# A change to a kernel

A Trainium2 kernel in raw Bass. Each change is traced through the code before it is run; then its result is given, and at the end why.

## The inputs

From the reference program:

~~~python
D_MODEL = 1024
BATCH = 1
SEQ = 256
DEPTH = 2
GRID_W = 64
MEM_LEN = 256
HEAD_DIM = 64
DA_HEADS = 4
DA_VDIM = 2 * HEAD_DIM
DA_QK = DA_HEADS * 2 * HEAD_DIM
DA_V = DA_HEADS * DA_VDIM
Q_BLOCK = 128
NA_HEADS = 8
NA_W = NA_HEADS * HEAD_DIM
NA_WIN_ROWS = 8
NA_WIN_COLS = 16
NA_QCOLS = 16
NA_KCOLS = 32
SC_W = 512
SC_K = 3
N_BRANCH = 3
BRANCH_W = 512
IN_SPLITS = (DA_QK, DA_QK, DA_V, NA_W, NA_W, NA_W, SC_W, SC_W, SC_W, N_BRANCH * D_MODEL)
IN_COLS = 7680
XA_HEADS = 4
XA_DIM = D_MODEL // XA_HEADS
D_FF = 2816
FFN_K = 3
ROPE_THETA = 10000.0
LN_EPS = 1e-5
D_MIX = D_MODEL
POOL_WIDTH = D_MIX // 4
POOL_WINDOWS = (2, 4, 8, 16)
POOL_GROUP = POOL_WIDTH // len(POOL_WINDOWS)
MOBA_WIDTH = D_MIX // 4
MOBA_HEADS = MOBA_WIDTH // HEAD_DIM
MOBA_BLOCK = 256
MOBA_TOPK = 3
MOBA_QCHUNK = 32
DIL_WIDTH = D_MIX // 4
DIL_HEADS = DIL_WIDTH // HEAD_DIM
DILATIONS = ((128, 1), (512, 4), (2048, 16))
CONV_WIDTH = D_MIX - POOL_WIDTH - MOBA_WIDTH - DIL_WIDTH
CONV_KERNEL = 31
def setup_inputs(seed=0):
    out = dict(first_inputs(seed))
    for name, value in second_inputs(seed + 1).items():
        if name != "x":
            out[name + "_2"] = value
    return out
def setup_inputs(seed=0):
    import zlib
    import numpy as np
    out = dict(_drawn_inputs(seed))
    spreads = {}
    factors = {'lam_q1': 6.622,
     'lam_q2': 4.96,
     'lam_k2': 7.276,
     'subln_g': 24.818,
     'rpb': 38.629,
     'ffn_conv_b': 8.0,
     'conv_b_2': 6.724,
     'conv_ln_b_2': 8.0}
    for name, (base, spread) in spreads.items():
        noise = np.random.default_rng([zlib.crc32(name.encode()), seed]).standard_normal(out[name].shape)
        drawn = base * np.exp(spread * noise) if base else spread * noise
        out[name] = __import__('jax').numpy.asarray(drawn.astype(out[name].dtype))
    for name, factor in factors.items():
        out[name] = (out[name] * factor).astype(out[name].dtype)
    return out
~~~

## The kernel

This version passes the check below. Parts that the changes do not touch are left out, as marked.

~~~python
import math
from contextlib import ExitStack
import numpy as np
import concourse.bass as bass
from concourse import mybir
P = 128
S = 256
D = 1024
KT = D // P
NB = KT // 2
DEPTH = 2
FF = 2816
FG = FF // 256
CH = 2048
RING = 3
LN_EPS, RMS_EPS = 1e-5, 1e-6
ALPHA = (2.0 * DEPTH) ** 0.25
TAPS = 31
TAP_PARTS = 5
TAP_RING = 3
DVE_TAPS = 10
LNS = 3
TURN = (6.28125, 2029 / 2.0 ** 20, 2 * math.pi - 6.28125 - 2029 / 2.0 ** 20)
PI32 = 3.1415925
F32 = mybir.dt.float32
F32R = mybir.dt.float32r
ALU = mybir.AluOpType
ACT = mybir.ActivationFunctionType
AX = mybir.AxisListType.X
# ... lines 30 to 51 left out
class Signal:
    def __init__(self, sem, steps):
        self.sem = sem
        self.value = {k: n + 1 for n, k in enumerate(steps)}
    def at(self, key):
        return self.value[key]
class Bank:
    def __init__(self):
        self.reader = None
    def claim(self, pe, signal, key):
        if self.reader is not None:
            pe.wait_ge(self.reader[0].sem, self.reader[0].at(self.reader[1]))
        self.reader = (signal, key)
def plan():
    chunks, heads, steps = [], [], {}
    def add(kind, role, l, j=0, **more):
        chunks.append(dict(kind=kind, role=role, l=l, j=j, c=len(chunks), **more))
        return len(chunks) - 1
    def at(pos, *step):
        steps.setdefault(pos, []).append(step)
    norm = 0
    for l in range(DEPTH):
        base = len(chunks)
        todo = {}
        def at(pos, *step):
            todo.setdefault(pos, []).append(step)
        def head(kind, j, pos, last):
            h = dict(kind=kind, l=l, j=j, n=len(heads))
            heads.append(h)
            at(pos, "scores", h)
            at(pos + 1, "turn", h)
            at(pos + 2, "mix", h)
            if last:
                at(pos + 3, "back", h)
# ... lines 86 to 114 left out
        where = {}
# ... lines 116 to 140 left out
        for pos, some in todo.items():
# ... lines 142 to 144 left out
    for l in range(DEPTH, 2 * DEPTH):
        for f in range(2):
# ... lines 147 to 163 left out
            def at(pos, *step):
                todo.setdefault(pos, []).append(step)
            def head(kind, j, pos):
                h = dict(kind=kind, l=l, j=j, n=len(heads))
                heads.append(h)
                at(pos, "scores", h)
                at(pos + 1, "turn", h)
                at(pos + 2, "mix", h)
                if j % 2:
                    at(pos + 3, "back", h)
# ... lines 174 to 188 left out
            for j in range(4):
                head("dil", j, base + 8 + j // 2)
            for n in range(TAP_PARTS):
                at(base + 3 + n, "taps", l, n)
            at(base + 3 + TAP_PARTS, "csquare", l)
            at(base + 9, "cstats", l)
            at(base + 10, "cspread", l)
            order = dict(rot=1, cstats=2, cspread=2, pool=2, back=3, mix=4, turn=5, scores=6, poolw=7, taps=8,
# ... lines 197 to 203 left out
def kernel_program(nc, xT, memT, consts, consts2, pos, par1, par2, bias, W, out):
    chunks, products, heads, steps, LAST = plan()
    END1 = 3 * DEPTH
    ctx = ExitStack()
    with ctx:
        def sb(name, shape, dt=F32, where=ctx):
            return where.enter_context(nc.sbuf_tensor(name, shape, dt))
        def sem(name):
            return ctx.enter_context(nc.semaphore(name))
# ... lines 213 to 228 left out
        rstdb = sb("rstdb", [P, S])
        rraw = sb("rraw", [P, 2, 512])
# ... lines 231 to 246 left out
        qr = sb("qr", [P, 4, S], where=att)
        kr = sb("kr", [P, 4, S], where=att)
# ... lines 249 to 279 left out
        oh = sb("oh", [P, KT, S], F32R, oxs)
        ol = sb("ol", [P, KT, S], F32R, oxs)
        oxs.close()
        conv = ExitStack()
        taprod = sb("taprod", [P, TAP_RING, 2, S], where=conv)
        tapsum = sb("tapsum", [P, 2, S], where=conv)
        conv.close()
        ff = ExitStack()
        fu = sb("fu", [P, 2, 512], where=ff)
        fgp = sb("fgp", [P, 2, 2, S + 2], where=ff)
# ... lines 290 to 295 left out
        cc = sb("cc", [P, NC2], where=ff)
        cs2 = sb("cs2", [P, 2, S], where=ff)
        angle = sb("angle", [P, 2, S], where=ff)
        posf = sb("posf", [P, S], where=ff)
        posi = sb("posi", [P, S], mybir.dt.int32, ff)
        q2 = sb("q2", [P, 2, 2, S], where=ff)
        k2 = sb("k2", [P, 2, 2, S], where=ff)
# ... lines 303 to 305 left out
        hpad = sb("hpad", [P, 2, S + TAPS - 1], where=ff)
        sgm = sb("sgm", [P, 512], where=ff)
        yc = sb("yc", [P, 2, S], where=ff)
# ... lines 309 to 313 left out
        accM = ctx.enter_context(nc.psum_tensor("accM", [P, 4, 512], F32))
        scoreP = ctx.enter_context(nc.psum_tensor("scoreP", [P, 2, 512], F32))
        turnP = ctx.enter_context(nc.psum_tensor("turnP", [P, 512], F32))
        outP = ctx.enter_context(nc.psum_tensor("outP", [P, 512], F32))
        def con(name):
            return c0[:, C0[name][0]:C0[name][1]]
        ident = con("ident")
        def col(name, i, n=1, table=P1):
            a = table[name][0] + i
            return par[:, a:a + n]
# ... lines 324 to 326 left out
        banks_of, claims, rot_bank, mix_bank, turn = {}, {}, {}, {}, 0
# ... lines 328 to 351 left out
        def sig(name, keys):
            return Signal(sem(name), keys)
# ... lines 354 to 366 left out
        def await_split(engine, c):
            signal = pool_lo if c in by_pool else split_lo
            engine.wait_ge(signal.sem, signal.at(c))
        used = sig("used", [c["c"] for c in products if "ends" not in c])
        ACT_TAKES = ("dq", "dk", "va", "qb", "kb", "vb", "gb", "gc", "gate", "xk", "xv", "xq", "fu", "fg",
                     "vm", "vd", "up")
        DVE_TAKES = ("hc", "branch", "sg", "su", "qm", "km", "qd", "kd", "cg", "ca")
        act_took = sig("act_took", [c["c"] for c in products if c["role"] in ACT_TAKES])
        dve_took = sig("dve_took", [c["c"] for c in products if c["role"] in DVE_TAKES])
        def finished(c):
            return (obank, (c["ends"], NB - 1)) if "ends" in c else (used, c["c"])
        def await_chunk(engine, c):
            signal, key = finished(c)
            engine.wait_ge(signal.sem, signal.at(key))
        def await_x(engine, n, b):
            if n in ended:
                engine.wait_ge(resid.sem, resid.at((n, b)))
            elif n == 0:
                engine.wait_ge(x_in[b], 16)
            else:
                engine.wait_ge(xnew.sem, xnew.at((END1, b)))
        def gain(n, k):
            if n == END1 + 1:
                return c0[:, C0["first_g"][0] + k:C0["first_g"][0] + k + 1]
            return col("norm_g", ((n - END1 - 1) % 3) * KT + k, 1, P2)
        def taker(c):
            return (act_took if c["role"] in ACT_TAKES else dve_took), c["c"]
# ... lines 394 to 447 left out
        rotated = sig("rotated", stage["rot"])
        roped = sig("roped", stage["rot"])
# ... lines 450 to 464 left out
        f_lo = sig("f_lo", groups)
        L2 = list(range(DEPTH, 2 * DEPTH))
        cg_tanh = sig("cg_tanh", L2)
        hpadded = sig("hpadded", L2)
        far = [(l, i) for l in L2 for i in range(DVE_TAPS, TAPS)]
        tap_made = sig("tap_made", far)
        tap_added = sig("tap_added", [k for k in far if k[1] > DVE_TAPS])
        tapped = sig("tapped", L2)
        c_sq = sig("c_sq", L2)
        c_stats = sig("c_stats", L2)
# ... lines 475 to 491 left out
        tabled = sem("tabled")
# ... lines 493 to 497 left out
        def slot(c):
            return c["p"] % RING
        def layer_of(c):
            return c["l"] % DEPTH
        def unpack(t, c):
            v = t[:, slot(c), :]
            if c["kind"] == "B":
                return v.rearrange("p (k n) -> p k n", k=4)
            if c["kind"] == "O":
                return v.rearrange("p (k n) -> p k n", k=2)
            return v.rearrange("p (k n) -> p k n", k=KT)
        def head_place(kind, j, part):
            if kind in ("diff", "win"):
                return (yh, yl)[part][:, 0, j, :] if kind == "diff" else (yh, yl)[part][:, 1, j // 2, :]
            return (zh, zl)[part][:, (2 if kind == "moba" else 4) + j // 2, :]
        def sum_column(kind, j):
            return 0 if kind == "diff" else 2 * (j % 4)
        def tap_range(part, dve):
            n, first = (DVE_TAPS, 0) if dve else (TAPS - DVE_TAPS, DVE_TAPS)
            size = -(-n // TAP_PARTS)
            return range(first + min(n, part * size), first + min(n, (part + 1) * size))
        def tap(i, m):
            return hpad[:, m, i:i + S], col("conv_w", m * TAPS + i, 1, P2)
        sums, var = small[:, 34:38], small[:, 2:4]
# ... lines 522 to 553 left out
        def _(pool):
            chain = sem("pool_chain")
            links = [0]
            def link(ins):
                links[0] += 1
                ins.then_inc(chain, 1)
                pool.wait_ge(chain, links[0])
            nc.gpsimd.memset(ones[:, :], 1.0).then_inc(set_up, 1)
            nc.gpsimd.memset(mhalf, -0.5).then_inc(set_up, 1)
            pool.wait_ge(set_up, 2)
            pool.dma_start(par[:, 0:NP1], par1[0]).then_inc(par_in, 16)
            def norm(n):
                pool.wait_ge(varied.sem, varied.at(n))
                nc.gpsimd.tensor_tensor(root, var, mhalf, ALU.pow).then_inc(rooted.sem, 1)
                if n in fed and n <= END1:
                    for b in range(1, NB):
                        pool.wait_ge(xhi.sem, xhi.at((n, b)))
                        k = slice(2 * b, 2 * b + 2)
                        nc.gpsimd.tensor_tensor(xl[:, k, :], x[:, k, :], xh[:, k, :].bitcast(F32), ALU.subtract)\
                            .then_inc(xlo1.sem, 1)
                if n == LNS:
                    pool.wait_ge(xnew.sem, xnew.at((n, NB - 1)))
                    pool.dma_start(par[:, 0:NP1], par1[1]).then_inc(par_in, 16)
                if n == END1 - 1:
                    last = by_role["xo", DEPTH - 1][-1]
                    await_chunk(pool, last)
                    pool.dma_start(cc[:, :], consts2).then_inc(cc_in, 16)
                    pool.dma_start(posi[:, :], pos).then_inc(pos_in, 16)
                if n == END1:
                    pool.wait_ge(xnew.sem, xnew.at((n, NB - 1)))
                    pool.dma_start(par[:, 0:NP2], par2[0]).then_inc(par_in, 16)
                if n == END1 + 3:
                    pool.wait_ge(xlo2.sem, xlo2.at((n, NB - 1)))
                    pool.dma_start(par[:, 0:NP2], par2[1]).then_inc(par_in, 16)
            norm(0)
            for c in chunks:
                for name, what, *more in steps.get(c["c"], []):
                    if name == "mix" and what["kind"] == "diff":
                        pool.wait_ge(omean.sem, omean.at(what["n"]))
                        nc.gpsimd.tensor_tensor(ort, oms, mhalf, ALU.pow).then_inc(oroot.sem, 1)
                    if name == "short":
                        pool.wait_ge(short_summed.sem, short_summed.at(what))
                        pool.wait_ge(act_took.sem, act_took.at(by_role["gb", what[0]][what[1]]["c"]))
                        nc.gpsimd.tensor_tensor(cv[:, :, :], cv[:, :, :], gbv[:, :, :], ALU.mult)\
                            .then_inc(yc_sum.sem, 1)
                    if name == "taps":
                        for i in tap_range(*more, False):
                            n = L2.index(what) * (TAPS - DVE_TAPS) + i - DVE_TAPS
                            pool.wait_ge(tap_made.sem, tap_made.at((what, i)))
                            if i > DVE_TAPS + 1:
                                pool.wait_ge(tap_added.sem, tap_added.at((what, i - 1)))
                            ins = None
                            if i > DVE_TAPS:
                                a = taprod[:, (n - 1) % TAP_RING, :, :] if i == DVE_TAPS + 1 else tapsum[:, :, :]
                                ins = nc.gpsimd.tensor_tensor(tapsum[:, :, :], a, taprod[:, n % TAP_RING, :, :], ALU.add)
                                ins.then_inc(tap_added.sem, 1)
                    if name == "cstats":
                        pool.wait_ge(c_var.sem, c_var.at(what))
                        nc.gpsimd.tensor_tensor(croot, cvar, mhalf, ALU.pow).then_inc(c_root.sem, 1)
                if c["c"] + 2 in by_pool:
                    n = c["c"] + 2
                    pool.wait_ge(split_hi.sem, split_hi.at(n))
                    nc.gpsimd.tensor_tensor(wlo[:, slot(chunks[n]), :], raw[:, n % RING, :],
                                            whi[:, slot(chunks[n]), :].bitcast(F32), ALU.subtract)\
# ... lines 618 to 623 left out
        def _(act):
            BEFORE_SPLIT = ("scores", "rot", "back",
                            "mix", "csquare", "yc", "lam", "cstats", "cspread", "pool", "poolw")
            def split(c):
                n = c["c"]
                act.wait_ge(landed[n % RING], 16 * (n // RING + 1))
                if c["kind"] == "M":
                    act.wait_ge(used.sem, used.at(c["after"]))
                    nc.scalar.activation(memh[:, :, :].rearrange("p k s -> p (k s)"), raw[:, n % RING, :],
                                         ACT.Copy).then_inc(split_hi.sem, 1)
                    return
                if c["p"] >= RING:
                    await_chunk(act, products[c["p"] - RING])
                nc.scalar.activation(whi[:, slot(c), :], raw[:, n % RING, :], ACT.Copy).then_inc(split_hi.sem, 1)
            splits = [0]
            def split_at(pos):
                while splits[0] <= min(pos, len(chunks) - 1):
                    splits[0] += 1
                    split(chunks[splits[0] - 1])
            def upper(n, b):
                for k in (2 * b, 2 * b + 1):
                    ins = nc.scalar.activation(xh[:, k, :], x[:, k, :], ACT.Copy, scale=gain(n, k))
                ins.then_inc(xhi.sem, 1)
            def square(n, b):
                if b >= 2:
                    act.wait_ge(summed.sem, summed.at((n, b - 1)))
                nc.scalar.activation(sq[:, b % 2, :], x[:, 2 * b:2 * b + 2, :].rearrange("p k s -> p (k s)"),
                                     ACT.Square).then_inc(squared.sem, 1)
# ... lines 652 to 700 left out
            def copy_out(dst, c, bank_ap):
                act.wait_ge(used.sem, used.at(c["c"]))
                nc.scalar.activation(dst, bank_ap, ACT.Copy).then_inc(act_took.sem, 1)
            def take(c, pos):
# ... lines 705 to 768 left out
                elif r == "cg":
                    act.wait_ge(dve_took.sem, dve_took.at(c["c"]))
                    nc.scalar.activation(sgm[:, :], sgm[:, :], ACT.Tanh, scale=0.5).then_inc(cg_tanh.sem, 1)
                return False
            def hidden(c):
                j = c["j"]
                if (j >= 2):
                    down = by_role["fo" if c["role"] == "fg" else "sd", c["l"]]
                    down = [d for d in down if d.get("f") == c.get("f") and d["j"] == j - 2][0]
                    await_chunk(act, down)
                act.wait_ge(f_prod.sem, f_prod.at(c["c"]))
                nc.scalar.activation(fh[:, j % 2, :, :].rearrange("p m s -> p (m s)"), fp[:, :], ACT.Copy,
                                     scale=0.5).then_inc(f_hi.sem, 1)
            def step(name, what, part=0):
                if name == "yc":
# ... lines 784 to 806 left out
                elif name == "turn":
                    n = what["n"]
                    act.wait_ge(turned.sem, turned.at(n))
                    nc.scalar.activation(eT[:, what["j"] % 2, :, :].rearrange("p a b -> p (a b)"), turnP[:, :],
                                         ACT.Copy).then_inc(turn_kept.sem, 1)
                elif name == "mix" and what["kind"] == "diff":
                    n = what["n"]
# ... lines 814 to 819 left out
                elif name == "back":
# ... lines 821 to 825 left out
                    else:
                        src = outP[:, 0:S]
                        dst = head_place(kind, j, 0)
                        kw = dict(scale=gsub) if kind == "diff" else {}
                    nc.scalar.activation(dst, src, ACT.Copy, **kw).then_inc(back_hi.sem, 1)
                elif name == "trig" and part == 2:
                    act.wait_ge(angled, 1)
                    nc.scalar.activation(cs2[:, :, :], angle[:, :, :], ACT.Sin).then_inc(tabled, 1)
                elif name == "taps":
                    act.wait_ge(hpadded.sem, hpadded.at(what))
                    for i in tap_range(part, False):
                        n = L2.index(what) * (TAPS - DVE_TAPS) + i - DVE_TAPS
                        if n >= TAP_RING:
                            act.wait_ge(tap_added.sem, tap_added.at(far[n - TAP_RING] if far[n - TAP_RING][1] > DVE_TAPS
                                                                         else far[n - TAP_RING + 1]))
                        for m in range(2):
                            src, w = tap(i, m)
                            ins = nc.scalar.activation(taprod[:, n % TAP_RING, m, :], src, ACT.Copy, scale=w)
                        ins.then_inc(tap_made.sem, 1)
                elif name == "csquare":
                    act.wait_ge(tapped.sem, tapped.at(what))
                    nc.scalar.activation(yc2[:, :, :], yc[:, :, :], ACT.Square).then_inc(c_sq.sem, 1)
                elif name == "cspread":
                    act.wait_ge(c_cen.sem, c_cen.at(what))
# ... lines 850 to 854 left out
                    nc.scalar.activation(sgm[:, :], yc2[:, :, :].rearrange("p a b -> p (a b)"), ACT.Tanh,
                                         scale=0.5).then_inc(c_tanh.sem, 1)
                    act.wait_ge(c_act.sem, c_act.at(what))
                    nc.scalar.activation(zh[:, 6:8, :], yc[:, :, :], ACT.Copy, scale=0.5).then_inc(c_hi.sem, 1)
                elif name == "pool":
                    act.wait_ge(pool_done.sem, pool_done.at(what["l"]))
# ... lines 861 to 870 left out
            for c in chunks:
                pos = c["c"]
                split_done = pos > 0 and take(chunks[pos - 1], pos)
                for name, what, *more in sorted(steps.get(pos, []), key=lambda s: s[0] != "taps"):
                    if name not in BEFORE_SPLIT and not split_done:
                        split_at(pos + 2)
                        split_done = True
# ... lines 878 to 882 left out
        def _(pe):
# ... lines 884 to 887 left out
            bank.update({f"acc{i}": b for i, b in enumerate(accB)})
            def mm(dst, a, b, start, stop=True):
                return nc.tensor.matmul(dst, a, b, start=start, stop=stop, skip_group_check=True)
            def norm_stats(n):
# ... lines 892 to 899 left out
                for signal, key, src in ((summed, (n, NB - 2), accq), (squared, (n, NB - 1), sq[:, (NB - 1) % 2, :])):
                    pe.wait_ge(signal.sem, signal.at(key))
                    for h in range(2):
                        ins = mm(outP[:, 0:S], ones[:, :], src[:, h * S:(h + 1) * S], signal is summed and h == 0,
                                 signal is squared and h == 1)
                ins.then_inc(stats.sem, 1)
            def norm_spread(n):
                turnB.claim(pe, *((centred, (n, NB - 1)) if n in lns + [LAST] else (spread_kept, n)))
                pe.wait_ge(diaged.sem, diaged.at(n))
                for t in range(2):
                    ins = mm(turnP[:, t * P:(t + 1) * P], ones[:, :], diag[:, t, 0, :], True)
                ins.then_inc(spread.sem, 1)
                if n in lns:
                    outB.claim(pe, centred, (n, NB - 1))
                    pe.wait_ge(mdiaged.sem, mdiaged.at(n))
                    for t in range(2):
                        ins = mm(outP[:, t * P:(t + 1) * P], ones[:, :], diag[:, t, 1, :], True)
                    ins.then_inc(mspread.sem, 1)
# ... lines 918 to 939 left out
                            pe.wait_ge(xlo.sem, xlo.at((c["norm"], k // 2)))
# ... lines 941 to 1030 left out
                        pe.wait_ge(roped.sem, roped.at(by_role["dk", what["l"]][j // 2]["c"]))
# ... lines 1032 to 1054 left out
                            pe.wait_ge(roped.sem, roped.at(by_role["kd" if i else "km", what["l"]][0]["c"]))
# ... lines 1056 to 1133 left out
            PE_STEPS = ("rot", "back", "mix", "turn", "scores", "pool", "poolw", "cstats", "cspread")
            SPREAD = 8
            pe.wait_ge(set_up, 2)
            def needs(c, name, what):
                if c["role"] == "wo":
                    return (name, what["kind"] if name == "back" else "") in {
                        0: [("poolw", "")], 1: [("back", "moba")], 2: [("back", "dil")], 3: [("cspread", "")]}[c["j"]]
                return c["role"] == "xo" and name == "back" and what["j"] == c["j"]
            hooks = {}
            def hook(c, k, fn):
                hooks.setdefault(c, {}).setdefault(k, []).append(fn)
# ... lines 1145 to 1175 left out
        def _(dve):
            chain = sem("dve_chain")
            links = [0]
            def link(ins):
                links[0] += 1
                ins.then_inc(chain, 1)
                dve.wait_ge(chain, links[0])
            v = nc.vector
            BEFORE_SPLIT = ("scores", "rot", "back",
                            "mix", "turn", "csquare", "yc", "lam", "cstats", "cspread", "pool", "poolw")
            def split(c):
                n = c["c"]
                if n in by_pool:
                    return
                dve.wait_ge(split_hi.sem, split_hi.at(n))
                if c["kind"] == "M":
                    v.tensor_tensor(meml[:, :, :].rearrange("p k s -> p (k s)"), raw[:, n % RING, :],
                                    memh[:, :, :].rearrange("p k s -> p (k s)").bitcast(F32), ALU.subtract)\
                        .then_inc(split_lo.sem, 1)
                    return
                v.tensor_tensor(wlo[:, slot(c), :], raw[:, n % RING, :], whi[:, slot(c), :].bitcast(F32),
                                ALU.subtract).then_inc(split_lo.sem, 1)
            splits = [0]
            def split_at(pos):
                while splits[0] <= min(pos, len(chunks) - 1):
                    splits[0] += 1
                    split(chunks[splits[0] - 1])
            def bank_of_x(b):
                return x[:, 2 * b:2 * b + 2, :]
            def lo_part(n, b):
                dve.wait_ge(xhi.sem, xhi.at((n, b)))
                for k in (2 * b, 2 * b + 1):
                    ins = v.scalar_tensor_tensor(xl[:, k, :], x[:, k, :], gain(n, k), xh[:, k, :].bitcast(F32),
                                                 ALU.mult, ALU.subtract)
                ins.then_inc(xlo2.sem, 1)
# ... lines 1211 to 1213 left out
                def add_squares(b):
                    dve.wait_ge(squared.sem, squared.at((n, b)))
                    if b == 0:
                        return
                    if b > 1:
                        dve.wait_ge(summed.sem, summed.at((n, b - 1)))
                    a = sq[:, 0, :] if b == 1 else accq
                    v.tensor_tensor(accq, a, sq[:, b % 2, :], ALU.add).then_inc(summed.sem, 1)
# ... lines 1222 to 1257 left out
                def c3(b):
                    return cen[:, b % 2, :].rearrange("p (m s) -> p m s", m=2)
                def scale(b):
                    if b >= 2:
                        dve.wait_ge(xnew.sem, xnew.at((n, b - 2)))
                    v.tensor_tensor(c3(b), bank_of_x(b), ra, ALU.mult).then_inc((centred if rms else scaled).sem, 1)
                def shift(b):
                    if b == 0:
                        dve.wait_ge(mspread.sem, mspread.at(n))
                    dve.wait_ge(scaled.sem, scaled.at((n, b)))
                    v.tensor_tensor(c3(b), c3(b), ma, ALU.subtract).then_inc(centred.sem, 1)
# ... lines 1269 to 1286 left out
            def own_tokens(rows, dst, q):
                own = diag[:, :, q, :]
                link(v.tensor_tensor(own, rows.rearrange("p (g s) -> p g s", s=P),
                                     ident.unsqueeze(1).broadcast_to([P, 2, P]), ALU.mult))
                return v.tensor_reduce(dst, own, AX, ALU.add)
            def tiny_stats(inv, centre, sums, msq_, var_, eps, done):
                link(own_tokens(outP[:, 0:S], sums[:, 2:4], 1))
                if centre:
                    link(v.scalar_tensor_tensor(msq_, sums[:, 0:2], inv * inv, sums[:, 0:2], ALU.mult, ALU.mult))
                    link(v.scalar_tensor_tensor(var_, sums[:, 2:4], inv, msq_, ALU.mult, ALU.subtract))
                    v.tensor_scalar(var_, var_, 0.0, eps, ALU.max, ALU.add).then_inc(done, 1)
                else:
                    v.tensor_scalar(var_, sums[:, 2:4], inv, eps, ALU.mult, ALU.add).then_inc(done, 1)
            def diagonals(inv, sums, root_, mroot_, done, mdone):
                for t in range(2):
                    ins = v.tensor_scalar(diag[:, t, 0, :], ident, root_[:, t:t + 1], None, ALU.mult)
                ins.then_inc(done, 1)
                if mdone is None:
                    return
                link(v.scalar_tensor_tensor(mroot_, sums[:, 0:2], inv, root_, ALU.mult, ALU.mult))
                for t in range(2):
                    ins = v.tensor_scalar(diag[:, t, 1, :], ident, mroot_[:, t:t + 1], None, ALU.mult)
                ins.then_inc(mdone, 1)
            def take(c, pos):
# ... lines 1311 to 1321 left out
                if r == "hc":
# ... lines 1323 to 1325 left out
                    dve.wait_ge(act_took.sem, act_took.at(by_role["gc", l][j]["c"]))
                    v.tensor_tensor(pc[:, :, 1:S + 1], gcv[:, :, :], pair, ALU.mult).then_inc(dve_took.sem, 1)
                elif r == "branch":
                    half, b = c["half"], c["b"]
# ... lines 1330 to 1335 left out
                    v.scalar_tensor_tensor(dst[:, :, :].rearrange("p a b -> p (a b)"),
                                           gates[:, b, :, :].rearrange("p a b -> p (a b)"), 1.0, src,
                                           ALU.add, ALU.mult).then_inc(dve_took.sem, 1)
                    if b:
                        dve.wait_ge(dve_took.sem, dve_took.at(c["c"]))
                        ins = v.tensor_tensor(macc[:, :, :], macc[:, :, :], mtmp[:, :, :], ALU.add)
                        if b == 1:
# ... lines 1343 to 1368 left out
                elif r == "sg":
                    if c.get("norm") is not None:
                        keep_spread(c["norm"])
                    v.tensor_tensor(fa[:, :].rearrange("p (m s) -> p m s", m=2), pair,
                                    rstdb[:, :].unsqueeze(1).broadcast_to([P, 2, S]), ALU.mult)\
                        .then_inc(dve_took.sem, 1)
                    dve.wait_ge(dve_took.sem, dve_took.at(c["c"]))
                    split_at(pos + 2)
                    dve.wait_ge(f_tanh.sem, f_tanh.at(c["c"]))
                    link(v.scalar_tensor_tensor(fa[:, :], fth[:, :], 1.0, fa[:, :], ALU.add, ALU.mult))
                    return True
                elif r == "su":
                    v.tensor_tensor(fu[:, 0, :].rearrange("p (m s) -> p m s", m=2), pair,
                                    rstdb[:, :].unsqueeze(1).broadcast_to([P, 2, S]), ALU.mult)\
                        .then_inc(dve_took.sem, 1)
                    dve.wait_ge(dve_took.sem, dve_took.at(c["c"]))
                    v.tensor_tensor(fp[:, :], fu[:, 0, :], fa[:, :], ALU.mult).then_inc(f_prod.sem, 1)
                    split_at(pos + 2)
                    hidden_lo(c)
                    return True
                elif r in ("qm", "km", "qd", "kd", "cg"):
                    if c.get("norm") is not None:
                        keep_spread(c["norm"])
                    dst = sgm[:, :] if r == "cg" else rraw[:, (r[0] == "k") * 1, :]
                    v.tensor_tensor(dst.rearrange("p (m s) -> p m s", m=2), pair,
                                    rstdb[:, :].unsqueeze(1).broadcast_to([P, 2, S]), ALU.mult)\
                        .then_inc(dve_took.sem, 1)
                elif r == "ca":
                    v.tensor_tensor(yc[:, :, :], pair, rstdb[:, :].unsqueeze(1).broadcast_to([P, 2, S]),
                                    ALU.mult).then_inc(dve_took.sem, 1)
                    dve.wait_ge(dve_took.sem, dve_took.at(c["c"]))
                    dve.wait_ge(cg_tanh.sem, cg_tanh.at(l))
                    hp = hpad[:, :, TAPS - 1:]
                    link(v.scalar_tensor_tensor(hp, sgm[:, :].rearrange("p (m s) -> p m s", m=2), 1.0, yc[:, :, :],
                                                ALU.add, ALU.mult))
                    v.tensor_scalar(hp, hp, 0.5, None, ALU.mult).then_inc(hpadded.sem, 1)
                    dve.wait_ge(hpadded.sem, hpadded.at(l))
                return False
            def keep_spread(n):
                dve.wait_ge(spread.sem, spread.at(n))
                v.tensor_copy(rstdb[:, :], turnP[:, 0:S]).then_inc(spread_kept.sem, 1)
                dve.wait_ge(spread_kept.sem, spread_kept.at(n))
            def hidden_lo(c):
                j = c["j"]
                dve.wait_ge(f_hi.sem, f_hi.at(c["c"]))
                v.scalar_tensor_tensor(fl[:, j % 2, :, :].rearrange("p m s -> p (m s)"), fp[:, :], 0.5,
                                       fh[:, j % 2, :, :].rearrange("p m s -> p (m s)").bitcast(F32),
                                       ALU.mult, ALU.subtract).then_inc(f_lo.sem, 1)
            def step(name, what, part=0):
                if name == "short":
                    j = what[1]
                    hc = by_role["hc", what[0]][j]["c"]
                    dve.wait_ge(dve_took.sem, dve_took.at(hc))
                    for i in range(3):
                        for m in range(2):
# ... lines 1424 to 1437 left out
                elif name == "lam":
# ... lines 1439 to 1442 left out
                    link(v.tensor_tensor(p2, q[:, :, 0, :], q[:, :, 1, :], ALU.mult))
                    v.tensor_reduce(lamv, p2, AX, ALU.add).then_inc(lam_sum.sem, 1)
                    dve.wait_ge(lam_exp.sem, lam_exp.at(what))
                    link(v.tensor_tensor(neglam, lame[:, 1:2], lame[:, 0:1], ALU.subtract))
                    link(v.tensor_tensor(neglam, neglam, col("lam_init", 0), ALU.subtract))
                    link(v.tensor_tensor(gsub, col("subln", 0), col("one_minus", 0), ALU.mult))
                elif name == "rot":
                    c = what
                    p2 = c["role"] in ("qm", "km", "qd", "kd")
                    k = c["role"] in ("dk", "km", "kd")
                    if p2:
                        dve.wait_ge(tabled, 1)
                        cos, sin = cs2[:, 0, :], cs2[:, 1, :]
                        dst = (k2 if k else q2)[:, (c["role"][1] == "d") * 1, :, :]
                    else:
                        cos, sin = con("cos1"), con("sin1")
                        dst = (kr if k else qr)[:, 2 * c["j"]:2 * c["j"] + 2, :]
                    rr = rraw[:, k * 1, :].rearrange("p (m s) -> p m s", m=2)
                    dve.wait_ge(rotated.sem, rotated.at(c["c"]))
                    link(v.tensor_tensor(rr, rr, cos.unsqueeze(1).broadcast_to([P, 2, S]), ALU.mult))
                    link(v.tensor_tensor(dst, accM[:, rot_bank[c["c"]], :].rearrange("p (m s) -> p m s", m=2),
                                         sin.unsqueeze(1).broadcast_to([P, 2, S]), ALU.mult))
                    v.tensor_tensor(dst, dst, rr, ALU.add).then_inc(roped.sem, 1)
                elif name == "scores":
                    n, kind, j = what["n"], what["kind"], what["j"]
                    e0 = 0 if kind == "diff" else 2 * (j % 2)
# ... lines 1469 to 1471 left out
                    if kind in ("win", "moba", "dil"):
# ... lines 1473 to 1481 left out
                        dve.wait_ge(biased.sem, biased.at(n))
                        v.tensor_reduce(nm, lg, AX, ALU.max, negate=True).then_inc(maxed.sem, 1)
                    else:
                        src = scoreP[:, :, :].rearrange("p a (t s) -> p (a t) s", t=2) if kind == "diff" else \
# ... lines 1486 to 1535 left out
                elif name == "trig":
                    trig(part)
                elif name == "taps":
                    for i in tap_range(part, True):
                        for m in range(2):
                            src, w = tap(i, m)
                            if i == 0:
                                ins = v.tensor_scalar(yc[:, m, :], src, w, col("conv_b", m, 1, P2), ALU.mult, ALU.add)
                            else:
                                ins = v.scalar_tensor_tensor(yc[:, m, :], src, w, yc[:, m, :], ALU.mult, ALU.add)
                        link(ins)
                elif name == "csquare":
                    dve.wait_ge(tap_added.sem, tap_added.at((what, TAPS - 1)))
                    v.tensor_tensor(yc[:, :, :], yc[:, :, :], tapsum[:, :, :], ALU.add).then_inc(tapped.sem, 1)
                elif name == "cstats":
                    dve.wait_ge(c_stats.sem, c_stats.at(what))
                    own_tokens(outP[:, S:], csums[:, 0:2], 0)
# ... lines 1553 to 1569 left out
                elif name == "poolw":
# ... lines 1571 to 1575 left out
                    ins.then_inc(poolw_lo.sem, 1)
            def trig(part):
                if part == 0:
                    dve.wait_ge(pos_in, 16)
                    dve.wait_ge(cc_in, 16)
                    link(v.tensor_copy(posf[:, :], posi[:, :]))
                    for m in range(2):
                        link(v.memset(hpad[:, m, 0:TAPS - 1], 0.0))
                    link(v.tensor_scalar(posf[:, :], posf[:, :], con("inv2"), None, ALU.mult))
                    return
                whole = 1.5 * 2.0 ** 23
                q, off = ((0, 0.25), (1, 0.0))[part - 1]
                k, a = cs2[:, q, :], angle[:, q, :]
                link(v.tensor_scalar(k, posf[:, :], 1.0 / (2 * math.pi), off, ALU.mult, ALU.add))
                link(v.tensor_scalar(k, k, whole, None, ALU.add))
                link(v.tensor_scalar(k, k, whole, None, ALU.subtract))
                link(v.scalar_tensor_tensor(a, k, -TURN[0], posf[:, :], ALU.mult, ALU.add))
                link(v.scalar_tensor_tensor(a, k, -TURN[1], a, ALU.mult, ALU.add))
                link(v.scalar_tensor_tensor(a, k, -TURN[2], a, ALU.mult, ALU.add))
                link(v.tensor_scalar(a, a, math.pi / 2 if q == 0 else 0.0, PI32, ALU.add, ALU.min))
                ins = v.tensor_scalar(a, a, -PI32, None, ALU.max)
                if q == 0:
                    link(ins)
                    return
                ins.then_inc(angled, 1)
# ... lines 1601 to 1616 left out
def tiles(v):
    v = v.reshape(-1, v.shape[-1] // P, P)
    return v.transpose(2, 0, 1).reshape(P, -1)
def weight_chunks(i, products):
    w = np.empty((len(products), P, CH), np.float32)
    at = {"dq": 0, "dk": 512, "va": 1024, "qb": 1536, "kb": 2048, "vb": 2560, "gb": 3072, "gc": 3584, "hc": 4096}
# ... lines 1623 to 1653 left out
    for name, key in (("xT", "x"), ("memT", "mem")):
# ... lines 1655 to 1686 left out
        lam = np.concatenate([i[k][l] for k in ("lam_q1", "lam_k1", "lam_q2", "lam_k2")])
# ... lines 1688 to 1692 left out
        conv = i["conv_w_2"][l].reshape(TAPS, 2, P).transpose(2, 1, 0).reshape(P, 2 * TAPS)
# ... lines 1694 to 1710 left out
def kernel(**inputs):
# ... lines 1712 to 1717 left out
    aps = [nc.dram_tensor(f"in_{n}", a.shape, mb.dt.from_np(a.dtype), kind="ExternalInput").ap()
           for n, a in arrays.items()]
    o = nc.dram_tensor("out", (P, KT, S), mb.dt.float32, kind="ExternalOutput").ap()
# ... lines 1721 to 1725 left out
~~~

## The check

Each version is built for the chip and then run in the instruction-level simulator with its race detector on. The run must end, and the outputs must be finite and agree with the reference within bounds. A version can fail by a data race, a semaphore race, a deadlock, NaN or inf, wrong values, a read of memory that it has not written, or a refusal by the build. The simulator fills memory that was never written with NaN and refuses most reads of bytes that still belong to an earlier tile. The race detector takes semaphore waits and drains, with what follows from them, as order. Queue order serves between TensorE's matmuls and transposes, except in the row-tile case below; on another engine it does not order a compute instruction's write after an earlier compute instruction's read, whatever the distance. It also counts as data races, when nothing orders them, two engines on one PSUM bank and 32-partition quadrant, reads included; two matmuls from different row tiles of one tiling mode into one bank and quadrant; and two Pool instructions in which different Q7 cores both read or both write the same 16 partitions, the cores being counted from each operand's start partition. A wait on an engine's compute instruction covers its earlier compute instructions. Most reads of SBUF or PSUM bytes last written under another tensor's name are refused, padding included.

## Change 1, to the kernel above

~~~diff
--- before.py
+++ after.py
@@ -16,9 +16,7 @@
 LN_EPS, RMS_EPS = 1e-5, 1e-6
 ALPHA = (2.0 * DEPTH) ** 0.25
 TAPS = 31
-TAP_PARTS = 5
-TAP_RING = 3
-DVE_TAPS = 10
+TAP_PARTS = 6
 LNS = 3
 TURN = (6.28125, 2029 / 2.0 ** 20, 2 * math.pi - 6.28125 - 2029 / 2.0 ** 20)
 PI32 = 3.1415925
@@ -189,8 +187,8 @@
             for j in range(4):
                 head("dil", j, base + 8 + j // 2)
             for n in range(TAP_PARTS):
-                at(base + 3 + n, "taps", l, n)
-            at(base + 3 + TAP_PARTS, "csquare", l)
+                at(base + 2 + n, "taps", l, n)
+            at(base + 2 + TAP_PARTS, "csquare", l)
             at(base + 9, "cstats", l)
             at(base + 10, "cspread", l)
             order = dict(rot=1, cstats=2, cspread=2, pool=2, back=3, mix=4, turn=5, scores=6, poolw=7, taps=8,
@@ -280,10 +278,6 @@
         oh = sb("oh", [P, KT, S], F32R, oxs)
         ol = sb("ol", [P, KT, S], F32R, oxs)
         oxs.close()
-        conv = ExitStack()
-        taprod = sb("taprod", [P, TAP_RING, 2, S], where=conv)
-        tapsum = sb("tapsum", [P, 2, S], where=conv)
-        conv.close()
         ff = ExitStack()
         fu = sb("fu", [P, 2, 512], where=ff)
         fgp = sb("fgp", [P, 2, 2, S + 2], where=ff)
@@ -296,6 +290,7 @@
         cc = sb("cc", [P, NC2], where=ff)
         cs2 = sb("cs2", [P, 2, S], where=ff)
         angle = sb("angle", [P, 2, S], where=ff)
+        csr = angle
         posf = sb("posf", [P, S], where=ff)
         posi = sb("posi", [P, S], mybir.dt.int32, ff)
         q2 = sb("q2", [P, 2, 2, S], where=ff)
@@ -465,10 +460,6 @@
         f_lo = sig("f_lo", groups)
         L2 = list(range(DEPTH, 2 * DEPTH))
         cg_tanh = sig("cg_tanh", L2)
-        hpadded = sig("hpadded", L2)
-        far = [(l, i) for l in L2 for i in range(DVE_TAPS, TAPS)]
-        tap_made = sig("tap_made", far)
-        tap_added = sig("tap_added", [k for k in far if k[1] > DVE_TAPS])
         tapped = sig("tapped", L2)
         c_sq = sig("c_sq", L2)
         c_stats = sig("c_stats", L2)
@@ -512,10 +503,8 @@
             return (zh, zl)[part][:, (2 if kind == "moba" else 4) + j // 2, :]
         def sum_column(kind, j):
             return 0 if kind == "diff" else 2 * (j % 4)
-        def tap_range(part, dve):
-            n, first = (DVE_TAPS, 0) if dve else (TAPS - DVE_TAPS, DVE_TAPS)
-            size = -(-n // TAP_PARTS)
-            return range(first + min(n, part * size), first + min(n, (part + 1) * size))
+        def tap_range(part):
+            return range(TAPS * part // TAP_PARTS, TAPS * (part + 1) // TAP_PARTS)
         def tap(i, m):
             return hpad[:, m, i:i + S], col("conv_w", m * TAPS + i, 1, P2)
         sums, var = small[:, 34:38], small[:, 2:4]
@@ -596,17 +585,6 @@
                         pool.wait_ge(act_took.sem, act_took.at(by_role["gb", what[0]][what[1]]["c"]))
                         nc.gpsimd.tensor_tensor(cv[:, :, :], cv[:, :, :], gbv[:, :, :], ALU.mult)\
                             .then_inc(yc_sum.sem, 1)
-                    if name == "taps":
-                        for i in tap_range(*more, False):
-                            n = L2.index(what) * (TAPS - DVE_TAPS) + i - DVE_TAPS
-                            pool.wait_ge(tap_made.sem, tap_made.at((what, i)))
-                            if i > DVE_TAPS + 1:
-                                pool.wait_ge(tap_added.sem, tap_added.at((what, i - 1)))
-                            ins = None
-                            if i > DVE_TAPS:
-                                a = taprod[:, (n - 1) % TAP_RING, :, :] if i == DVE_TAPS + 1 else tapsum[:, :, :]
-                                ins = nc.gpsimd.tensor_tensor(tapsum[:, :, :], a, taprod[:, n % TAP_RING, :, :], ALU.add)
-                                ins.then_inc(tap_added.sem, 1)
                     if name == "cstats":
                         pool.wait_ge(c_var.sem, c_var.at(what))
                         nc.gpsimd.tensor_tensor(croot, cvar, mhalf, ALU.pow).then_inc(c_root.sem, 1)
@@ -831,17 +809,6 @@
                 elif name == "trig" and part == 2:
                     act.wait_ge(angled, 1)
                     nc.scalar.activation(cs2[:, :, :], angle[:, :, :], ACT.Sin).then_inc(tabled, 1)
-                elif name == "taps":
-                    act.wait_ge(hpadded.sem, hpadded.at(what))
-                    for i in tap_range(part, False):
-                        n = L2.index(what) * (TAPS - DVE_TAPS) + i - DVE_TAPS
-                        if n >= TAP_RING:
-                            act.wait_ge(tap_added.sem, tap_added.at(far[n - TAP_RING] if far[n - TAP_RING][1] > DVE_TAPS
-                                                                         else far[n - TAP_RING + 1]))
-                        for m in range(2):
-                            src, w = tap(i, m)
-                            ins = nc.scalar.activation(taprod[:, n % TAP_RING, m, :], src, ACT.Copy, scale=w)
-                        ins.then_inc(tap_made.sem, 1)
                 elif name == "csquare":
                     act.wait_ge(tapped.sem, tapped.at(what))
                     nc.scalar.activation(yc2[:, :, :], yc[:, :, :], ACT.Square).then_inc(c_sq.sem, 1)
@@ -871,7 +838,7 @@
             for c in chunks:
                 pos = c["c"]
                 split_done = pos > 0 and take(chunks[pos - 1], pos)
-                for name, what, *more in sorted(steps.get(pos, []), key=lambda s: s[0] != "taps"):
+                for name, what, *more in steps.get(pos, []):
                     if name not in BEFORE_SPLIT and not split_done:
                         split_at(pos + 2)
                         split_done = True
@@ -1182,7 +1149,7 @@
                 dve.wait_ge(chain, links[0])
             v = nc.vector
             BEFORE_SPLIT = ("scores", "rot", "back",
-                            "mix", "turn", "csquare", "yc", "lam", "cstats", "cspread", "pool", "poolw")
+                            "mix", "turn", "yc", "lam", "cstats", "cspread", "pool", "poolw")
             def split(c):
                 n = c["c"]
                 if n in by_pool:
@@ -1386,28 +1353,37 @@
                     split_at(pos + 2)
                     hidden_lo(c)
                     return True
-                elif r in ("qm", "km", "qd", "kd", "cg"):
-                    if c.get("norm") is not None:
-                        keep_spread(c["norm"])
-                    dst = sgm[:, :] if r == "cg" else rraw[:, (r[0] == "k") * 1, :]
-                    v.tensor_tensor(dst.rearrange("p (m s) -> p m s", m=2), pair,
+                elif r == "cg":
+                    keep_spread(c["norm"])
+                    v.tensor_tensor(sgm[:, :].rearrange("p (m s) -> p m s", m=2), pair,
                                     rstdb[:, :].unsqueeze(1).broadcast_to([P, 2, S]), ALU.mult)\
                         .then_inc(dve_took.sem, 1)
+                    scale_tables()
+                elif r in ("qm", "km", "qd", "kd"):
+                    cos, sin = (csr[:, i, :].unsqueeze(1).broadcast_to([P, 2, S]) for i in range(2))
+                    rr = rraw[:, (r[0] == "k") * 1, :].rearrange("p (m s) -> p m s", m=2)
+                    v.tensor_tensor(rr, pair, sin, ALU.mult)
+                    v.tensor_tensor(turned_to(c), pair, cos, ALU.mult).then_inc(dve_took.sem, 1)
                 elif r == "ca":
-                    v.tensor_tensor(yc[:, :, :], pair, rstdb[:, :].unsqueeze(1).broadcast_to([P, 2, S]),
-                                    ALU.mult).then_inc(dve_took.sem, 1)
+                    v.scalar_tensor_tensor(yc[:, :, :], pair, 0.5, rstdb[:, :].unsqueeze(1).broadcast_to([P, 2, S]),
+                                           ALU.mult, ALU.mult).then_inc(dve_took.sem, 1)
                     dve.wait_ge(dve_took.sem, dve_took.at(c["c"]))
                     dve.wait_ge(cg_tanh.sem, cg_tanh.at(l))
-                    hp = hpad[:, :, TAPS - 1:]
-                    link(v.scalar_tensor_tensor(hp, sgm[:, :].rearrange("p (m s) -> p m s", m=2), 1.0, yc[:, :, :],
-                                                ALU.add, ALU.mult))
-                    v.tensor_scalar(hp, hp, 0.5, None, ALU.mult).then_inc(hpadded.sem, 1)
-                    dve.wait_ge(hpadded.sem, hpadded.at(l))
+                    link(v.scalar_tensor_tensor(hpad[:, :, TAPS - 1:], sgm[:, :].rearrange("p (m s) -> p m s", m=2),
+                                                1.0, yc[:, :, :], ALU.add, ALU.mult))
                 return False
             def keep_spread(n):
                 dve.wait_ge(spread.sem, spread.at(n))
                 v.tensor_copy(rstdb[:, :], turnP[:, 0:S]).then_inc(spread_kept.sem, 1)
                 dve.wait_ge(spread_kept.sem, spread_kept.at(n))
+            def scale_tables():
+                dve.wait_ge(tabled, 1)
+                link(v.tensor_tensor(csr[:, :, :], cs2[:, :, :], rstdb[:, :].unsqueeze(1).broadcast_to([P, 2, S]),
+                                     ALU.mult))
+            def turned_to(c):
+                if c["role"] in ("dq", "dk"):
+                    return (kr if c["role"] == "dk" else qr)[:, 2 * c["j"]:2 * c["j"] + 2, :]
+                return (k2 if c["role"][0] == "k" else q2)[:, (c["role"][1] == "d") * 1, :, :]
             def hidden_lo(c):
                 j = c["j"]
                 dve.wait_ge(f_hi.sem, f_hi.at(c["c"]))
@@ -1448,21 +1424,19 @@
                     link(v.tensor_tensor(gsub, col("subln", 0), col("one_minus", 0), ALU.mult))
                 elif name == "rot":
                     c = what
-                    p2 = c["role"] in ("qm", "km", "qd", "kd")
                     k = c["role"] in ("dk", "km", "kd")
-                    if p2:
-                        dve.wait_ge(tabled, 1)
-                        cos, sin = cs2[:, 0, :], cs2[:, 1, :]
-                        dst = (k2 if k else q2)[:, (c["role"][1] == "d") * 1, :, :]
+                    turned_ = accM[:, rot_bank[c["c"]], :].rearrange("p (m s) -> p m s", m=2)
+                    dst = turned_to(c)
+                    dve.wait_ge(rotated.sem, rotated.at(c["c"]))
+                    if c["role"] in ("dq", "dk"):
+                        cos, sin = (con(q).unsqueeze(1).broadcast_to([P, 2, S]) for q in ("cos1", "sin1"))
+                        rr = rraw[:, k * 1, :].rearrange("p (m s) -> p m s", m=2)
+                        link(v.tensor_tensor(rr, rr, cos, ALU.mult))
+                        link(v.tensor_tensor(dst, turned_, sin, ALU.mult))
+                        v.tensor_tensor(dst, dst, rr, ALU.add).then_inc(roped.sem, 1)
                     else:
-                        cos, sin = con("cos1"), con("sin1")
-                        dst = (kr if k else qr)[:, 2 * c["j"]:2 * c["j"] + 2, :]
-                    rr = rraw[:, k * 1, :].rearrange("p (m s) -> p m s", m=2)
-                    dve.wait_ge(rotated.sem, rotated.at(c["c"]))
-                    link(v.tensor_tensor(rr, rr, cos.unsqueeze(1).broadcast_to([P, 2, S]), ALU.mult))
-                    link(v.tensor_tensor(dst, accM[:, rot_bank[c["c"]], :].rearrange("p (m s) -> p m s", m=2),
-                                         sin.unsqueeze(1).broadcast_to([P, 2, S]), ALU.mult))
-                    v.tensor_tensor(dst, dst, rr, ALU.add).then_inc(roped.sem, 1)
+                        dve.wait_ge(dve_took.sem, dve_took.at(c["c"]))
+                        v.tensor_tensor(dst, turned_, dst, ALU.add).then_inc(roped.sem, 1)
                 elif name == "scores":
                     n, kind, j = what["n"], what["kind"], what["j"]
                     e0 = 0 if kind == "diff" else 2 * (j % 2)
@@ -1536,17 +1510,17 @@
                 elif name == "trig":
                     trig(part)
                 elif name == "taps":
-                    for i in tap_range(part, True):
+                    for i in tap_range(part):
                         for m in range(2):
                             src, w = tap(i, m)
                             if i == 0:
                                 ins = v.tensor_scalar(yc[:, m, :], src, w, col("conv_b", m, 1, P2), ALU.mult, ALU.add)
                             else:
                                 ins = v.scalar_tensor_tensor(yc[:, m, :], src, w, yc[:, m, :], ALU.mult, ALU.add)
-                        link(ins)
-                elif name == "csquare":
-                    dve.wait_ge(tap_added.sem, tap_added.at((what, TAPS - 1)))
-                    v.tensor_tensor(yc[:, :, :], yc[:, :, :], tapsum[:, :, :], ALU.add).then_inc(tapped.sem, 1)
+                        if i < TAPS - 1:
+                            link(ins)
+                    if part == TAP_PARTS - 1:
+                        ins.then_inc(tapped.sem, 1)
                 elif name == "cstats":
                     dve.wait_ge(c_stats.sem, c_stats.at(what))
                     own_tokens(outP[:, S:], csums[:, 0:2], 0)
~~~

### Trace

1. Hunks in order.
- Constants: `TAP_PARTS` 5 to 6; `TAP_RING` and `DVE_TAPS` go.
- Plan: `taps` at base+2..base+7 (was base+3..base+7); `csquare` stays at base+8 (3+5 = 2+6).
- `taprod`, `tapsum` removed; `csr = angle` added.
- `hpadded`, `far`, `tap_made`, `tap_added` removed; `tap_range(part)` splits 31 taps.
- Pool and ACT `taps` branches removed; ACT no longer sorts `taps` first.
- DVE `BEFORE_SPLIT` loses `csquare`.
- DVE `take`: `cg` calls `scale_tables()`; `qm/km/qd/kd` write `rr` and `turned_to(c)` from PSUM; `ca` folds the 0.5 in.
- DVE `rot`: second-phase roles become one add.
- DVE `taps` runs all taps and increments `tapped`; the `csquare` body goes.

2. Removed names. The printed users of `hpadded`, `tap_made`, `tap_added`, `taprod` and `tapsum` are all deleted with them. `conv` was closed before `ff` opened, so its bytes were overlaid; removing it adds no space. `csr` adds none either.

3. Tap ranges. `31*part//6` gives bounds 0, 5, 10, 15, 20, 25, 31. Part 0 does taps 0..4, part 3 does 15..19, part 5 does 25..30. Every tap appears once. `tapped` is incremented once per layer, by `ins` of i=30, m=1, matching `sig("tapped", L2)` with two keys.

4. Is the `yc` accumulation ordered? For i=0, m=0 and m=1 write separate halves, then `link(ins)` waits on the m=1 instruction, which covers m=0. Tap 1 reads `yc` after that wait, and so on to i=30. The Trainium skill's VectorE page says the per-op DRAIN does not make a same-engine read-after-write safe, so these links carry the order. Tap 30 has no link, but ACT's `csquare` waits `tapped`, and DVE's `cstats` waits `c_stats`, which follows on ACT's square if the unseen PE step keeps its wait. Part 5 to the consumer is closed by `tapped`.

5. Is `hpad` complete before tap 0? `ca` writes `hpad[:, :, TAPS-1:]` inside `link`, so the data is waited on once `take(ca)` has run. Taps at base+2 run after `take(chunks[base+1])`, so `ca` must be at base or base+1. The chunk list is left out. `ca` must come after `cg`, because it waits `cg_tanh`. Nine second-phase products (cg, ca, qm, km, vm, qd, kd, vd, up) with `dil` scores at base+8 fit cg, ca coming first, though no printed line proves it. The padding comes from the linked memset in `trig(0)`. In the second layer, earlier tap reads of `hpad` are covered by later DVE links.

6. Arithmetic of `ca`. Before: (tanh+1)·a·rstd, then ·0.5. After: `yc` = pair·0.5·rstdb, then (tanh+1)·yc. Same value. `yc` is read after the wait on `dve_took.at(c["c"])`, and tap 0 overwrites it after the link. One tensor input is in PSUM, which is legal.

7. `cg`: `keep_spread(c["norm"])` is now unconditional, so `cg` must carry the layer's norm. `ca` uses `rstdb` without refreshing it and must follow `cg`, which agrees with `cg` being first. The key itself is on an omitted line.

8. `csr`, who writes and reads? `angle` is written by `trig` and read by ACT in `ACT.Sin`, which increments `tabled`. `scale_tables` waits `tabled` at 1, so `cs2` is written and ACT's read of `angle` has ended before `csr` overwrites it. `rstdb` is fresh by the `spread_kept` wait. The product is linked, so `qm` reads it safely. For the next layer's overwrite, prior readers are `qm..kd` takes; each role's `rot` waits `dve_took.at(c["c"])`, covering both reads. `cs2` itself stays intact, so layer two scales the original tables again. The bytes keep the tensor `angle`, so no foreign-name read arises.

9. Can `tabled` deadlock? DVE now waits for it at `take(cg)` rather than at the first rotation. ACT raises it in `trig` part 2 after `angled`, which DVE raises in its own `trig` step. If those steps were placed after `cg` it would hang. Their positions are omitted. `cc` and `posi` are fetched at norm END1-1, before the first second-phase feed-forward part, so there is room for them earlier. This stays a residual risk.

10. New rotary order. Take: `rr = pair·sin·rstd`, `dst = pair·cos·rstd`; PE turns `rr`; rot adds the turned bank to `dst`. Multiplying by sin before the turn equals multiplying after it when both rows of a pair share the same sin, with the sign in the turning matrix. `inv2` and the matrix are omitted; paired rotary rows share a frequency.
- `dve_took` sits on the second instruction, and its completion covers `rr`, so a PE waiting on it and the bank's next claimant are both safe.
- The `rot` add waits `rotated` and `dve_took`, closing the read of `dst` and the turned bank. It has one PSUM input.
- `roped` is still raised once per role.

11. Is `dst` written too early, now at take? In the second layer, PE reads of `q2`/`k2` by the first layer's scores lie far behind, and DVE has waited on those scores' results. `rraw` slot 0 passes from `qm` to `qd`: DVE waits `rotated` for `qm`, ending PE's read, and the add no longer touches `rr`. First-layer bytes of `q2` overlay tensors of the finished first phase.

12. Splits and `csquare`. On DVE `csquare` now triggers `split_at(base+10)` before its empty body. Were it sorted before `scores`, DVE would wait for ACT's split while ACT's `scores` step waits for DVE's maximum: a hang if ACT split only after that step. The printed part of `order` puts `scores=6` and `taps=8`; the rank of `csquare` is on the omitted continuation, apparently after 8. With a late rank, the scores are finished first. ACT waits `tapped` in `csquare`, raised by DVE at base+7, so no cycle appears there. `taps` on ACT is now an empty name that, up to base+6, triggers the split after rank 6, like DVE.

13. Weighing. No printed line yields a fault. Remaining risks are the omitted places of `trig`, `ca` and `csquare`: a hang first, wrong values second. The riskiest new access is the overwrite of `angle` through `csr`, closed by `dve.wait_ge(tabled, 1)` and the link after it. The forecast is a pass.

Verdict before the run: it passes the check (chance of passing: 76 in 100).

### Result

The version passed the check. It also gave the right result on a Trainium2 chip.

## Why change 1 passed

A near version deadlocked:

~~~text
DeadlockException: Deadlock detected!
simulate(): machine quiescent with 20 timeline(s) still parked — deadlock:
  core 0 I-15417: parked on SemWait { wait: SyncWait { sync_type: semaphore, id: 104, ant_name: Some("split_lo"), wait_mode: sem_ge_imm, wait_value: Some(213), wait_reg: None }, receive_overhead_ns: 12 }
  core 0 I-23922: parked on SemWait { wait: SyncWait { sync_type: semaphore, id: 103, ant_name: Some("split_hi"), wait_mode: sem_ge_imm, wait_value: Some(220), wait_reg: None }, receive_overhead_ns: 7 }
[cut]
~~~

From that version to this one (the hunks that bear on the fault; 7 others are left out):

~~~diff
--- before.py
+++ after.py
@@ -467,8 +461,4 @@
         L2 = list(range(DEPTH, 2 * DEPTH))
         cg_tanh = sig("cg_tanh", L2)
-        hpadded = sig("hpadded", L2)
-        far = [(l, i) for l in L2 for i in range(DVE_TAPS, TAPS)]
-        tap_made = sig("tap_made", far)
-        tap_added = sig("tap_added", [k for k in far if k[1] > DVE_TAPS])
         tapped = sig("tapped", L2)
         c_sq = sig("c_sq", L2)
@@ -598,15 +586,4 @@
                         nc.gpsimd.tensor_tensor(cv[:, :, :], cv[:, :, :], gbv[:, :, :], ALU.mult)\
                             .then_inc(yc_sum.sem, 1)
-                    if name == "taps":
-                        for i in tap_range(*more, False):
-                            n = L2.index(what) * (TAPS - DVE_TAPS) + i - DVE_TAPS
-                            pool.wait_ge(tap_made.sem, tap_made.at((what, i)))
-                            if i > DVE_TAPS + 1:
-                                pool.wait_ge(tap_added.sem, tap_added.at((what, i - 1)))
-                            ins = None
-                            if i > DVE_TAPS:
-                                a = taprod[:, (n - 1) % TAP_RING, :, :] if i == DVE_TAPS + 1 else tapsum[:, :, :]
-                                ins = nc.gpsimd.tensor_tensor(tapsum[:, :, :], a, taprod[:, n % TAP_RING, :, :], ALU.add)
-                                ins.then_inc(tap_added.sem, 1)
                     if name == "cstats":
                         pool.wait_ge(c_var.sem, c_var.at(what))
@@ -833,15 +810,4 @@
                     act.wait_ge(angled, 1)
                     nc.scalar.activation(cs2[:, :, :], angle[:, :, :], ACT.Sin).then_inc(tabled, 1)
-                elif name == "taps":
-                    act.wait_ge(hpadded.sem, hpadded.at(what))
-                    for i in tap_range(part, False):
-                        n = L2.index(what) * (TAPS - DVE_TAPS) + i - DVE_TAPS
-                        if n >= TAP_RING:
-                            act.wait_ge(tap_added.sem, tap_added.at(far[n - TAP_RING] if far[n - TAP_RING][1] > DVE_TAPS
-                                                                         else far[n - TAP_RING + 1]))
-                        for m in range(2):
-                            src, w = tap(i, m)
-                            ins = nc.scalar.activation(taprod[:, n % TAP_RING, m, :], src, ACT.Copy, scale=w)
-                        ins.then_inc(tap_made.sem, 1)
                 elif name == "csquare":
                     act.wait_ge(tapped.sem, tapped.at(what))
@@ -1552,8 +1518,8 @@
                             else:
                                 ins = v.scalar_tensor_tensor(yc[:, m, :], src, w, yc[:, m, :], ALU.mult, ALU.add)
-                        link(ins)
-                elif name == "csquare":
-                    dve.wait_ge(tap_added.sem, tap_added.at((what, TAPS - 1)))
-                    v.tensor_tensor(yc[:, :, :], yc[:, :, :], tapsum[:, :, :], ALU.add).then_inc(tapped.sem, 1)
+                        if i < TAPS - 1:
+                            link(ins)
+                    if part == TAP_PARTS - 1:
+                        ins.then_inc(tapped.sem, 1)
                 elif name == "cstats":
                     dve.wait_ge(c_stats.sem, c_stats.at(what))
~~~

The change could most easily have broken at the handover of `hpad` to the taps. The new `ca` drops `.then_inc(hpadded.sem, 1)`, which is safe only because no wait on `hpadded` remains. DVE now runs all 31 taps itself, after `link(v.scalar_tensor_tensor(hpad[:, :, TAPS-1:], ...))`; each tap but the last is linked, and `ins.then_inc(tapped.sem, 1)` releases ACT's `csquare`.

The near version already has the new `ca`, since no printed hunk between the two touches it and the headers show no net change of lines between ACT's `taps` and DVE's, where the old `ca` is three lines longer, but keeps ACT's `act.wait_ge(hpadded.sem, hpadded.at(what))`. Left-out lines cannot raise `hpadded` either: they also stand in the passing version, where the name is gone. So ACT must park there. It then makes no later `split_hi`, and `tap_made`, `tap_added` and `tapped` stall behind it. The message's parked waits, `split_hi` at 220 and `split_lo` at 213, fit as consequences; the cut list does not show the `hpadded` wait, so naming it rests on the code. In the kernel before the change, `ca` raised `hpadded` on its last multiply.

The deciding rule is from the code: a semaphore wait needs an increment somewhere. The near version on a chip: not run.

The trace in hindsight. The forecast was right. Step 2 decided it: "The printed users of `hpadded`" are deleted together, which is what the near version lacks; the step checked names and did not say that `ca` lost the increment, and step 13 named `angle` as riskiest instead. Steps 4, 5, 7, 9, 10, 11 and 12 rest partly on left-out lines: the PE wait before `c_stats`, the places of `cg`, `ca` and `trig`, the turning matrix, and the rank of `csquare`. The pass settles the hang doubts of 9 and 12 and the sin-before-turn doubt of 10 for this check; the chip run also gave the right result. Recounted: bounds 0, 5, 10, 15, 20, 25, 31, and `csquare` at base+8, splitting to base+10.

To carry over. When work moves from several engines to one and a producer's semaphore increment is dropped, check that every wait on that semaphore goes too, and that the remaining engine orders its own read after the write.
